# HGRN block: intra-block score product and its causal copy over the 128-token block

A Trainium2 kernel in Tile, reviewed for correctness before it was run.

## The reference

~~~python
import jax, jax.numpy as jnp
from jax import lax
import numpy as np
D_MODEL = 1024
BATCH = 1
SEQ = 4096
DEPTH = 1
ATTN_WIDTH = D_MODEL // 2
HGRN_WIDTH = D_MODEL - ATTN_WIDTH
MIX_WIDTH = ATTN_WIDTH + HGRN_WIDTH
ATTN_HEAD_DIM = 64
ATTN_HEADS = ATTN_WIDTH // ATTN_HEAD_DIM
HGRN_EXPAND = 128
HGRN_HEADS = HGRN_WIDTH // HGRN_EXPAND
DILATED_PATTERNS = ((128, 1), (512, 4), (2048, 16))
ATTN_BLOCK = 128
ROPE_THETA = 500000.0
ROPE_DIMS = ATTN_HEAD_DIM // 4
HGRN_CHUNK = 64
NORM_EPS = 1e-6
IN_COLS = 4 * ATTN_WIDTH + 4 * HGRN_WIDTH
kernel_name = "hymba_dilated_attn_hgrn2_hybrid"
def _rmsnorm(x, w):
    xf = x.astype(jnp.float32)
    y = xf * lax.rsqrt(jnp.mean(xf * xf, axis=-1, keepdims=True) + NORM_EPS)
    return (y * w.astype(jnp.float32)).astype(x.dtype)
def _head_rmsnorm(o, w, n_heads):
    b, s, width = o.shape
    oh = o.reshape(b, s, n_heads, width // n_heads)
    oh = oh * lax.rsqrt(jnp.mean(oh * oh, axis=-1, keepdims=True) + NORM_EPS)
    return oh.reshape(b, s, width) * w.astype(jnp.float32)
def _partial_rotary(t, positions):
    half = ROPE_DIMS // 2
    inv_freq = ROPE_THETA ** (-jnp.arange(half, dtype=jnp.float32) * (2.0 / ROPE_DIMS))
    ang = positions.astype(jnp.float32)[..., None] * inv_freq
    cos = jnp.cos(ang)[:, :, None, :]
    sin = jnp.sin(ang)[:, :, None, :]
    t = t.astype(jnp.float32)
    t1, t2, rest = t[..., :half], t[..., half:ROPE_DIMS], t[..., ROPE_DIMS:]
    return jnp.concatenate([t1 * cos - t2 * sin, t2 * cos + t1 * sin, rest], axis=-1)
def _dilated_window_attn(q, k, v, window, dilation):
    b, h, s, e = q.shape
    span = window // dilation
    sub_len = s // dilation
    n_blk = -(-sub_len // ATTN_BLOCK)
    pad = n_blk * ATTN_BLOCK - sub_len
    def to_blocks(t):
        t = t.reshape(b, h, sub_len, dilation, e).transpose(0, 1, 3, 2, 4)
        t = jnp.pad(t, ((0, 0), (0, 0), (0, 0), (0, pad), (0, 0)))
        return t.reshape(b, h, dilation, n_blk, ATTN_BLOCK, e)
    def with_prev(t):
        prev = jnp.concatenate([jnp.zeros_like(t[:, :, :, :1]), t[:, :, :, :-1]], axis=3)
        return jnp.concatenate([prev, t], axis=4)
    qb, kb, vb = to_blocks(q), to_blocks(k), to_blocks(v)
    kw, vw = with_prev(kb), with_prev(vb)
    scores = jnp.einsum('bhrnqe,bhrnke->bhrnqk', qb, kw) * (e ** -0.5)
    qi = jnp.arange(ATTN_BLOCK)[:, None]
    kj = jnp.arange(2 * ATTN_BLOCK)[None, :]
    dist = ATTN_BLOCK + qi - kj
    band = (dist >= 0) & (dist <= span)
    first = (jnp.arange(n_blk) == 0)[:, None, None]
    mask = band[None] & ~(first & (kj < ATTN_BLOCK)[None])
    scores = jnp.where(mask, scores, -jnp.inf)
    m = jnp.max(scores, axis=-1)
    p = jnp.exp(scores - m[..., None])
    l = jnp.sum(p, axis=-1)
    o = jnp.einsum('bhrnqk,bhrnke->bhrnqe', p, vw)
    def from_blocks(t):
        tail = t.shape[5:]
        t = t.reshape(b, h, dilation, n_blk * ATTN_BLOCK, *tail)[:, :, :, :sub_len]
        t = jnp.moveaxis(t, 2, 3)
        return t.reshape(b, h, s, *tail)
    return from_blocks(o), from_blocks(m), from_blocks(l)
def _longnet_mixture(q, k, v):
    outs = [_dilated_window_attn(q, k, v, w, d) for (w, d) in DILATED_PATTERNS]
    m_all = jnp.stack([o[1] for o in outs], axis=0)
    m_top = jnp.max(m_all, axis=0)
    wts = jnp.exp(m_all - m_top)
    num = sum(wts[i][..., None] * outs[i][0] for i in range(len(outs)))
    den = sum(wts[i] * outs[i][2] for i in range(len(outs)))
    return num / den[..., None]
def _hgrn2_chunked(q, k, v, log_f):
    b, h, s, e = q.shape
    ev = v.shape[-1]
    nc = s // HGRN_CHUNK
    rs = lambda t: t.reshape(b, h, nc, HGRN_CHUNK, t.shape[-1])
    q, k, v, log_f = rs(q), rs(k), rs(v), rs(log_f)
    cum = jnp.cumsum(log_f, axis=3)
    last = cum[:, :, :, -1:]
    q_dec = q * jnp.exp(cum)
    k_inv = k * jnp.exp(-cum)
    k_end = k * jnp.exp(last - cum)
    causal = jnp.tril(jnp.ones((HGRN_CHUNK, HGRN_CHUNK), dtype=bool))
    att = jnp.where(causal, jnp.einsum('bhnte,bhnse->bhnts', q_dec, k_inv), 0.0)
    o_intra = jnp.einsum('bhnts,bhnsv->bhntv', att, v)
    chunk_decay = jnp.exp(last[:, :, :, 0])
    def step(state, xs):
        qd, ke, vc, dec = xs
        o = jnp.einsum('bhte,bhev->bhtv', qd, state)
        state = dec[..., None] * state + jnp.einsum('bhte,bhtv->bhev', ke, vc)
        return state, o
    xs = (jnp.moveaxis(q_dec, 2, 0), jnp.moveaxis(k_end, 2, 0),
          jnp.moveaxis(v, 2, 0), jnp.moveaxis(chunk_decay, 2, 0))
    state0 = jnp.zeros((b, h, e, ev), jnp.float32)
    _, o_inter = lax.scan(step, state0, xs)
    o = o_intra + jnp.moveaxis(o_inter, 0, 2)
    return o.reshape(b, h, s, ev)
def setup_inputs(seed: int = 0) -> dict:
    key = jax.random.key(seed)
    ks = jax.random.split(key, 10)
    x = jax.random.normal(ks[0], (BATCH, SEQ, D_MODEL), jnp.float32)
    offset = jax.random.randint(ks[1], (BATCH, 1), 0, 4096, dtype=jnp.int32)
    positions = (offset + jnp.arange(SEQ, dtype=jnp.int32)[None, :]).astype(jnp.int32)
    w_in = jax.random.normal(ks[2], (DEPTH, D_MODEL, IN_COLS), jnp.float32) * D_MODEL ** -0.5
    w_out = jax.random.normal(ks[3], (DEPTH, MIX_WIDTH, D_MODEL), jnp.float32) * MIX_WIDTH ** -0.5
    mix_norm_w = 1.0 + 0.02 * jax.random.normal(ks[4], (DEPTH, D_MODEL), jnp.float32)
    attn_out_norm_w = 1.0 + 0.02 * jax.random.normal(ks[5], (DEPTH, ATTN_WIDTH), jnp.float32)
    hgrn_out_norm_w = 1.0 + 0.02 * jax.random.normal(ks[6], (DEPTH, HGRN_WIDTH), jnp.float32)
    hgrn_lb_raw = 0.1 * jax.random.normal(ks[7], (DEPTH + 1, HGRN_WIDTH), jnp.float32)
    final_norm_w = 1.0 + 0.02 * jax.random.normal(ks[8], (D_MODEL,), jnp.float32)
    return {"x": x, "positions": positions, "w_in": w_in, "w_out": w_out,
            "mix_norm_w": mix_norm_w, "attn_out_norm_w": attn_out_norm_w,
            "hgrn_out_norm_w": hgrn_out_norm_w, "hgrn_lb_raw": hgrn_lb_raw,
            "final_norm_w": final_norm_w}
def reference(x, positions, w_in, w_out, mix_norm_w, attn_out_norm_w,
              hgrn_out_norm_w, hgrn_lb_raw, final_norm_w):
    b, s, _ = x.shape
    f32 = jnp.float32
    lower_bounds = jnp.cumsum(jax.nn.softmax(hgrn_lb_raw.astype(f32), axis=0), axis=0)
    split_at = [ATTN_WIDTH * i for i in range(1, 5)] + \
               [4 * ATTN_WIDTH + HGRN_WIDTH * i for i in range(1, 4)]
    for layer in range(DEPTH):
        hn = _rmsnorm(x, mix_norm_w[layer])
        proj = hn @ w_in[layer]
        aq, ak, av, ag, hq, hf, hi, hg = jnp.split(proj, split_at, axis=-1)
        aq = _partial_rotary(aq.reshape(b, s, ATTN_HEADS, ATTN_HEAD_DIM), positions)
        ak = _partial_rotary(ak.reshape(b, s, ATTN_HEADS, ATTN_HEAD_DIM), positions)
        av = av.reshape(b, s, ATTN_HEADS, ATTN_HEAD_DIM).astype(f32)
        bhse = lambda t: t.transpose(0, 2, 1, 3)
        attn = _longnet_mixture(bhse(aq), bhse(ak), bhse(av))
        attn = attn.transpose(0, 2, 1, 3).reshape(b, s, ATTN_WIDTH)
        lb = lower_bounds[layer]
        f = lb + (1.0 - lb) * jax.nn.sigmoid(hf.astype(f32))
        hkey = 1.0 - f
        hquery = jax.nn.silu(hq.astype(f32))
        hh = lambda t: t.reshape(b, s, HGRN_HEADS, HGRN_EXPAND).transpose(0, 2, 1, 3)
        rec = _hgrn2_chunked(hh(hquery), hh(hkey), hh(hi.astype(f32)), hh(jnp.log(f)))
        rec = rec.transpose(0, 2, 1, 3).reshape(b, s, HGRN_WIDTH)
        y_attn = _head_rmsnorm(attn, attn_out_norm_w[layer], ATTN_HEADS) * jax.nn.silu(ag.astype(f32))
        y_hgrn = _head_rmsnorm(rec, hgrn_out_norm_w[layer], HGRN_HEADS) * jax.nn.silu(hg.astype(f32))
        mixed = jnp.concatenate([y_attn, y_hgrn], axis=-1).astype(x.dtype)
        x = x + mixed @ w_out[layer]
    return _rmsnorm(x, final_norm_w)
_first_inputs = setup_inputs
def setup_inputs(seed=0):
    import zlib
    import numpy as np
    out = dict(_first_inputs(seed))
    spreads = {}
    factors = {}
    for name, (base, spread) in spreads.items():
        noise = np.random.default_rng([zlib.crc32(name.encode()), seed]).standard_normal(out[name].shape)
        drawn = base * np.exp(spread * noise) if base else spread * noise
        out[name] = __import__('jax').numpy.asarray(drawn.astype(out[name].dtype))
    for name, factor in factors.items():
        out[name] = (out[name] * factor).astype(out[name].dtype)
    return out
_narrow_inputs = setup_inputs
def setup_inputs(seed=0):
    out = dict(_narrow_inputs(seed))
    wider = {'mix_norm_w': 3.6,
     'attn_out_norm_w': 8.65,
     'hgrn_out_norm_w': 8.59,
     'hgrn_lb_raw': 12.0,
     'final_norm_w': 3.37}
    for name, times in wider.items():
        mean = out[name].mean()
        out[name] = (mean + times * (out[name] - mean)).astype(out[name].dtype)
    return out
_drawn_inputs = setup_inputs
def setup_inputs(seed=0):
    import zlib
    import numpy as np
    out = dict(_drawn_inputs(seed))
    spreads = {}
    factors = {}
    for name, (base, spread) in spreads.items():
        noise = np.random.default_rng([zlib.crc32(name.encode()), seed]).standard_normal(out[name].shape)
        drawn = base * np.exp(spread * noise) if base else spread * noise
        out[name] = __import__('jax').numpy.asarray(drawn.astype(out[name].dtype))
    for name, factor in factors.items():
        out[name] = (out[name] * factor).astype(out[name].dtype)
    return out
~~~

## The kernel before

This version passed the check below.

~~~python
from contextlib import ExitStack
import numpy as np
import concourse.bacc as bacc
import concourse.bass as bass
import concourse.tile as tile
from concourse import mybir
from concourse._compat import with_exitstack
from concourse.bass_utils import run_bass_kernel_spmd
F32 = mybir.dt.float32
F32R = mybir.dt.float32r
I32 = mybir.dt.int32
U8 = mybir.dt.uint8
AF = mybir.ActivationFunctionType
ALU = mybir.AluOpType
AX = mybir.AxisListType
PSUM = bass.MemoryType.PSUM
DRAM = bass.MemoryType.DRAM
S = 4096
D = 1024
NB = 32
KT = 8
NH = 8
EPS = 1e-6
NEG = -1e30
TWO_PI = 6.283185307179586
C1 = 6.28125
C2 = float(np.float32(1.9353071795e-03))
C3 = TWO_PI - C1 - C2
MAGIC = 12582912.0
BIG = 1.0e19
ORDER = ["A0", "A1", "A2", "A3", "H0", "H1", "H2", "H3"]
def cols(t, r, d, j, n, p=slice(None)):
    a = r + d * 128 * j
    return t[p, a : a + d * (128 * n - 1) + 1 : d]
@with_exitstack
def layer(ctx: ExitStack, tc: tile.TileContext, x, xT, xP, pos, w_in, w_out, nw, anw, hnw, lbraw, fnw,
          ident_in, mask_in, trih_in, invf_in, out):
    nc = tc.nc
    V, A, G, T = nc.vector, nc.scalar, nc.gpsimd, nc.tensor
    dma = nc.sync.dma_start
    const = ctx.enter_context(tc.tile_pool(name="const", bufs=1))
    dram = ctx.enter_context(tc.tile_pool(name="scratch", bufs=1, space=DRAM))
    ps_p = ctx.enter_context(tc.tile_pool(name="ps_p", bufs=2, space=PSUM))
    ps_t = ctx.enter_context(tc.tile_pool(name="ps_t", bufs=3, space=PSUM))
    ps_o = ctx.enter_context(tc.tile_pool(name="ps_o", bufs=1, space=PSUM))
    ps_h = ctx.enter_context(tc.tile_pool(name="ps_h", bufs=1, space=PSUM))
    qk_d = [dram.tile([128, 4, S], F32, name=f"qk_d{p}") for p in range(4)]
    v_d = [dram.tile([S, 2, 128], F32, name=f"v_d{p}") for p in range(4)]
    sg_d = dram.tile([S, 512], F32, name="sg_d")
    y_d = dram.tile([S, D], F32, name="y_d")
    ml_d = dram.tile([NH, 2, 2, S], F32, name="ml_d")
    omlb_d = dram.tile([1, 512], F32, name="omlb_d")
    rstd_d = dram.tile([1, S], F32, name="rstd_d")
    ident = const.tile([128, 128], F32, name="ident")
    mask = const.tile([128, 256], F32, name="mask")
    trih = const.tile([128, 128], F32, name="trih")
    caus = const.tile([128, 128], U8, name="caus")
    nwt = const.tile([128, KT], F32, name="nwt")
    nnwt = const.tile([128, KT], F32, name="nnwt")
    mid = ExitStack()
    wp = mid.enter_context(tc.tile_pool(name="wp", bufs=8))
    xp = mid.enter_context(tc.tile_pool(name="xp", bufs=2))
    one = ExitStack()
    p1p = one.enter_context(tc.tile_pool(name="p1p", bufs=4))
    rcos = const.tile([128, NB, 8], F32, name="rcos")
    rsin = const.tile([128, NB, 8], F32, name="rsin")
    ssq = const.tile([128, NB], F32, name="ssq")
    rstd = const.tile([128, NB], F32, name="rstd")
    nrstd = const.tile([128, NB], F32, name="nrstd")
    dma(nwt, nw)
    V.tensor_scalar(nnwt, nwt, -1.0, None, op0=ALU.mult)
    def rotary_tables():
        su = p1p
        pt = su.tile([128, NB], I32, name="pt", bufs=1)
        pf = su.tile([128, NB], F32, name="pf", bufs=1)
        inv = su.tile([128, 8], F32, name="inv", bufs=1)
        dma(pt, pos)
        dma(inv, invf_in)
        V.tensor_copy(pf, pt)
        ang = su.tile([128, NB, 8], F32, name="ang", bufs=1)
        kk = su.tile([128, NB, 8], F32, name="kk", bufs=1)
        wrap = su.tile([128, NB, 8], F32, name="wrap", bufs=1)
        G.tensor_tensor(ang, pf.unsqueeze(2).to_broadcast([128, NB, 8]), inv.unsqueeze(1).to_broadcast([128, NB, 8]),
                        op=ALU.mult)
        G.tensor_scalar(kk, ang, 1.0 / TWO_PI, MAGIC, op0=ALU.mult, op1=ALU.add)
        G.tensor_scalar(kk, kk, MAGIC, None, op0=ALU.subtract)
        for c in (C1, C2, C3):
            V.scalar_tensor_tensor(ang, kk, -c, ang, op0=ALU.mult, op1=ALU.add)
        lim = 3.1415925
        G.tensor_scalar(kk, ang, TWO_PI / 4, None, op0=ALU.add)
        G.tensor_scalar(wrap, kk, TWO_PI / 2, -TWO_PI, op0=ALU.is_gt, op1=ALU.mult)
        G.tensor_tensor(kk, kk, wrap, op=ALU.add)
        for t in (ang, kk):
            G.tensor_scalar(t, t, lim, -lim, op0=ALU.min, op1=ALU.max)
        A.activation(rsin, ang, AF.Sin)
        A.activation(rcos, kk, AF.Sin)
    def constants():
        for t, src in ((ident, ident_in), (mask, mask_in), (trih, trih_in)):
            dma(t, src)
        V.tensor_scalar(caus, trih, 0.0, None, op0=ALU.is_gt)
    def lower_bounds():
        lb = p1p.tile([4, 2, 128], F32, name="lb", bufs=1)
        mx = p1p.tile([4, 128], F32, name="lbm", bufs=1)
        dma(lb, lbraw.rearrange("t (h e) -> h t e", h=4))
        V.tensor_max(mx, lb[:, 0], lb[:, 1])
        for t in range(2):
            V.tensor_sub(lb[:, t], lb[:, t], mx)
        A.activation(lb, lb, AF.Exp)
        V.tensor_add(mx, lb[:, 0], lb[:, 1])
        V.reciprocal(mx, mx)
        V.tensor_mul(mx, mx, lb[:, 1])
        dma(omlb_d.rearrange("o (h e) -> (o h) e", h=4), mx)
    def rsqrt(pool, u, n, scale, eps, tag):
        m = pool.tile([128, n], F32, name=tag + "m")
        V.tensor_scalar(m, u, scale, eps, op0=ALU.mult, op1=ALU.add)
        r = pool.tile([128, n], F32, name=tag + "r")
        A.activation(r, m, AF.Ln)
        A.activation(r, r, AF.Exp, scale=-0.5)
        q = pool.tile([128, n], F32, name=tag + "q")
        V.tensor_mul(q, r, r)
        V.tensor_mul(q, q, m)
        V.tensor_scalar(q, q, -0.5, 1.5, op0=ALU.mult, op1=ALU.add)
        V.tensor_mul(r, r, q)
        return r
    def after(i, j):
        tc.add_manual_dep(i.ins, j.ins.name, mybir.DependencyInfo(mybir.DependencyClass.NoSync, mybir.DependencyReason.DATA),
                          reason="order of accumulation groups in a bank")
    def fetch_w(g, k, rp, tag, bufs):
        raw = rp.tile([128, 512], F32, name=tag, bufs=bufs)
        dma(raw, w_in[g, k])
        return raw
    def load_w(g, wp, n, rp, tag, bufs, raws=()):
        for k in range(KT):
            raw = raws[k] if k < len(raws) else fetch_w(g, k, rp, tag, bufs)
            hi = wp.tile([128, 512], F32R, name="whi", bufs=n)
            lo = wp.tile([128, 512], F32R, name="wlo", bufs=n)
            if ORDER[g][0] == "H":
                parts = ((slice(0, 128), nnwt), (slice(128, 512), nwt))
            else:
                parts = ((slice(0, 512), nwt),)
            for c, s in parts:
                A.activation(hi[:, c], raw[:, c], AF.Copy, scale=s[:, k : k + 1])
                V.scalar_tensor_tensor(lo[:, c], raw[:, c], s[:, k : k + 1], hi[:, c].bitcast(F32),
                                       op0=ALU.mult, op1=ALU.subtract)
            yield hi, lo
    def load_x(b, lo_eng):
        res = []
        with tc.high_priority():
            for h in range(2):
                raw = xp.tile([128, 512], F32, name="raw", bufs=3)
                dma(raw, xT[b, :, h * 512 : (h + 1) * 512])
                hi = xp.tile([128, 512], F32R, name="xhi", bufs=4)
                lo = xp.tile([128, 512], F32R, name="xlo", bufs=4)
                A.activation(hi, raw, AF.Copy)
                lo_eng.tensor_tensor(lo, raw, hi.bitcast(F32), op=ALU.subtract)
                res.append((hi, lo))
        return res
    def project(X, W):
        ps = ps_p.tile([128, 512], F32, name="proj")
        for k in range(KT):
            hi, lo = X[k // 4]
            c = slice((k % 4) * 128, (k % 4 + 1) * 128)
            whi, wlo = W[k]
            T.matmul(ps, hi[:, c], whi, start=(k == 0), stop=False)
            T.matmul(ps, hi[:, c], wlo, start=False, stop=False)
            T.matmul(ps, lo[:, c], whi, start=False, stop=(k == KT - 1))
        return ps
    def load_pair(t):
        res = []
        with tc.high_priority():
            for q in range(4):
                raw = xp.tile([128, 512], F32, name="raw", bufs=3)
                dma(raw, xP[t, :, q * 512 : (q + 1) * 512])
                hi = xp.tile([128, 512], F32R, name="xhi", bufs=4)
                lo = xp.tile([128, 512], F32R, name="xlo", bufs=4)
                A.activation(hi, raw, AF.Copy)
                G.tensor_tensor(lo, raw, hi.bitcast(F32), op=ALU.subtract)
                res.append((hi, lo))
        return res
    def accumulate(groups):
        first = None
        for k in range(KT):
            for g, (o, pairs) in enumerate(groups):
                for n, (l, r) in enumerate(pairs(k)):
                    m = T.matmul(o, l, r, start=first is None, stop=(k == KT - 1 and g == len(groups) - 1 and n == 2))
                    if first is None:
                        first = m
                    elif k == 0 and n == 0:
                        after(m, first)
    def project_T(X, W):
        ps = ps_p.tile([128, 512], F32, name="proj")
        def pairs(c):
            def f(k):
                xs = slice(k % 2 * 256, k % 2 * 256 + 256)
                (xh, xl), (wh, wl) = X[k // 2], W[k]
                return (wh[:, c], xh[:, xs]), (wh[:, c], xl[:, xs]), (wl[:, c], xh[:, xs])
            return f
        accumulate([(ps[:, 256 * n : 256 * (n + 1)], pairs(slice(128 * n, 128 * (n + 1)))) for n in range(2)])
        return ps
    def project_N(X, W):
        ps = ps_p.tile([128, 512], F32, name="proj")
        def pairs(n):
            def f(k):
                a = k % 2 * 256 + n * 128
                xs, c = slice(a, a + 128), slice(256, 512)
                (xh, xl), (wh, wl) = X[k // 2], W[k]
                return (xh[:, xs], wh[:, c]), (xh[:, xs], wl[:, c]), (xl[:, xs], wh[:, c])
            return f
        accumulate([(ps[:, 256 * n : 256 * (n + 1)], pairs(n)) for n in range(2)])
        return ps
    def row_sums(b):
        s2 = p1p.tile([128, 2], F32, name="s2")
        for h in range(2):
            xr = xp.tile([128, 512], F32, name="raw", bufs=3)
            dma(xr, x[b * 128 : (b + 1) * 128, h * 512 : (h + 1) * 512])
            A.activation(xr, xr, AF.Square, accum_out=s2[:, h : h + 1])
        V.tensor_add(ssq[:, b : b + 1], s2[:, 0:1], s2[:, 1:2])
    def row_stats(b):
        r = rsqrt(p1p, ssq[:, b : b + 1], 1, 1.0 / D, EPS, "rs")
        V.tensor_copy(rstd[:, b : b + 1], r)
        V.tensor_scalar(nrstd[:, b : b + 1], r, -1.0, None, op0=ALU.mult)
    def sigm(e):
        V.tensor_scalar(e, e, BIG, 1.0, op0=ALU.min, op1=ALU.add)
        A.activation(e, e, AF.Ln)
        A.activation(e, e, AF.Exp, scale=-1.0)
    def attn_rows(pool, p, b, ps, gv, pt_):
        bs = slice(b * 128, (b + 1) * 128)
        rt = pool.tile([128, 512], F32, name="rt")
        A.activation(rt, ps, AF.Copy, scale=rstd[:, b : b + 1])
        t2 = pool.tile([128, 4, 16], F32, name="rot")
        c = rt[:, 0:256].rearrange("p (q e) -> p q e", q=4)
        sn = rsin[:, b : b + 1, :].to_broadcast([128, 4, 8])
        V.scalar_tensor_tensor(t2[:, :, 0:8], c[:, :, 8:16], -1.0, sn, op0=ALU.mult, op1=ALU.mult)
        V.tensor_mul(t2[:, :, 8:16], c[:, :, 0:8], sn)
        c4 = c[:, :, 0:16].rearrange("p q (h e) -> p q h e", h=2)
        V.tensor_mul(c4, c4, rcos[:, b : b + 1, :].unsqueeze(1).to_broadcast([128, 4, 2, 8]))
        V.tensor_add(c[:, :, 0:16], c[:, :, 0:16], t2)
        hl = pool.tile([128, 2, 128], F32R, name="hl")
        rv = rt[:, 256:384].rearrange("p (q e) -> p q e", q=2)
        V.tensor_copy(hl[:, :, 0:64], rv)
        G.tensor_tensor(hl[:, :, 64:128], rv, hl[:, :, 0:64].bitcast(F32), op=ALU.subtract)
        dma(v_d[p][bs], hl.bitcast(F32))
        for q in range(2):
            T.transpose(pt_[:, q * 128 : (q + 1) * 128], rt[:, q * 128 : (q + 1) * 128], ident)
        st = pool.tile([128, 4, 128], F32R, name="stk")
        sf = st.rearrange("p n c -> p (n c)")
        A.activation(sf[:, 0:256], pt_, AF.Copy)
        V.tensor_sub(sf[:, 256:512], pt_, sf[:, 0:256].bitcast(F32))
        dma(qk_d[p][:, :, bs], st.bitcast(F32))
        e = pool.tile([128, 128], F32, name="sg")
        A.activation(e, rt[:, 384:512], AF.Exp, scale=-1.0)
        sigm(e)
        V.tensor_mul(e, e, rt[:, 384:512])
        V.tensor_mul(e, e, gv)
        dma(sg_d[bs, p * 128 : (p + 1) * 128], e)
    hst = {}
    def load_vec(pool, name):
        p = int(name[1])
        c = slice(p * 128, (p + 1) * 128)
        v0 = pool.tile([128, 128], F32, name="gv0" + name[0], bufs=3 if name[0] == "A" else 2)
        dma(v0, (anw if name[0] == "A" else hnw)[:, c].partition_broadcast(128))
        if name[0] == "A":
            return v0
        v1 = pool.tile([128, 2], F32, name="gv1", bufs=2)
        dma(v1[:, 0:1], omlb_d[:, c].rearrange("o c -> c o"))
        V.tensor_scalar(v1[:, 1:2], v1[:, 0:1], -1.0, None, op0=ALU.mult)
        return v0, v1
    def hgrn_gates(t, ps):
        omlb, nomlb = hvec[1][:, 0:1], hvec[1][:, 1:2]
        rb = hp.tile([128, 256], F32, name="hrb", bufs=2)
        dma(rb, rstd_d[:, t * 256 : (t + 1) * 256].partition_broadcast(128))
        z = hp.tile([128, 2, 256], F32, name="hz", bufs=1)
        e = hp.tile([128, 2, 256], F32, name="he", bufs=1)
        V.tensor_tensor(z, ps.rearrange("p (a c) -> p a c", a=2), rb.unsqueeze(1).to_broadcast([128, 2, 256]), op=ALU.mult)
        A.activation(e, z, AF.Exp, scale=-1.0)
        sigm(e)
        G.tensor_tensor(z[:, 1], z[:, 1], e[:, 1], op=ALU.mult)
        cum = hp.tile([128, 256], F32, name="hcum", bufs=1)
        A.activation(cum, e[:, 0], AF.Ln, scale=nomlb, bias=1.0)
        V.tensor_tensor_scan(cum, keep, cum, 0.0, op0=ALU.mult, op1=ALU.add)
        half = hp.tile([128, 2], F32, name="hhalf", bufs=1)
        V.tensor_scalar(half, cum[:, 127:256:128], 0.5, None, op0=ALU.mult)
        for n in range(2):
            c = slice(128 * n, 128 * (n + 1))
            V.tensor_scalar(cum[:, c], cum[:, c], half[:, n : n + 1], None, op0=ALU.subtract)
        ea = hp.tile([128, 256], F32, name="hea", bufs=2)
        A.activation(ea, cum, AF.Exp)
        A.activation(cum, cum, AF.Exp, scale=-1.0)
        qd = hp.tile([128, 256], F32, name="hqd", bufs=2)
        G.tensor_tensor(qd, z[:, 1], ea, op=ALU.mult)
        kd = hp.tile([128, 256], F32, name="hkd", bufs=2)
        V.scalar_tensor_tensor(kd, e[:, 0], omlb, cum, op0=ALU.mult, op1=ALU.mult)
        return qd, kd, ea
    def hgrn_values(t, ps):
        n0 = 2 * t % 4
        if n0 == 0:
            hst["gv"] = hp.tile([128, 4, 256], F32, name="hgv", bufs=2)
            hst["ss"] = hp.tile([128, 4], F32, name="hss", bufs=2)
        gv = hst["gv"][:, n0 : n0 + 2]
        for n in range(2):
            b = 2 * t + n
            A.activation(gv[:, n], ps[:, 256 * n : 256 * (n + 1)], AF.Copy, scale=rstd[:, b : b + 1])
        e = hp.tile([128, 2, 128], F32, name="heg", bufs=1)
        A.activation(e, gv[:, :, 0:128], AF.Exp, scale=-1.0)
        sigm(e)
        G.tensor_tensor(gv[:, :, 0:128], gv[:, :, 0:128], e, op=ALU.mult)
        G.tensor_tensor(gv[:, :, 0:128], gv[:, :, 0:128], hvec[0].unsqueeze(1).to_broadcast([128, 2, 128]), op=ALU.mult)
    def hgrn_block(hh, b, qd, kd, g):
        st = hst
        vo = st["gv"][:, b % 4, 128:256]
        p = ps_h.tile([128, 512], F32, name=f"hp{b % 2 + 1}")
        T.matmul(p[0:64, 0:128], kd[:, 0:64], qd, start=True, stop=True)
        T.matmul(p[64:128, 64:128], kd[:, 64:128], qd[:, 64:128], start=True, stop=True)
        T.transpose(p[:, 384:512], kd, ident)
        k = hp.tile([128, 128], F32, name="hk", bufs=2)
        A.activation(k, p[:, 384:512], AF.Copy)
        att = atts[b % 2]
        V.copy_predicated(att[0:64, :], caus[0:64, :], p[0:64, 0:128])
        V.copy_predicated(att[64:128, 64:128], caus[64:128, 64:128], p[64:128, 64:128])
        kv = T.matmul(p[:, 128:256], k, vo, start=True, stop=True)
        po = p[:, 256:384]
        o1 = T.matmul(po, att, vo, start=True, stop=(b == 0))
        after(o1, kv)
        if b > 0:
            sp = hp.tile([128, 128], F32, name="hs", bufs=2)
            V.tensor_scalar(sp, st["R"], st["g"], g, op0=ALU.mult, op1=ALU.mult)
            T.matmul(po, qd, sp, start=False, stop=True)
        R = hp.tile([128, 128], F32, name="hR", bufs=2)
        if b > 0:
            V.tensor_add(R, p[:, 128:256], sp)
        else:
            V.tensor_copy(R, p[:, 128:256])
        st["R"], st["g"] = R, g
        A.activation(vo, po, AF.Copy)
        sq = hp.tile([128, 128], F32, name="hsq", bufs=1)
        A.activation(sq, vo, AF.Square, accum_out=st["ss"][:, b % 4 : b % 4 + 1])
        if b % 4 == 3:
            r = rsqrt(hp, st["ss"], 4, 1.0 / 128, EPS, "hr")
            gv = st["gv"]
            for i in range(4):
                V.scalar_tensor_tensor(gv[:, i, 128:256], gv[:, i, 128:256], r[:, i : i + 1], gv[:, i, 0:128],
                                       op0=ALU.mult, op1=ALU.mult)
            b0 = b - 3
            dma(y_d[b0 * 128 : (b0 + 4) * 128, 512 + hh * 128 : 512 + (hh + 1) * 128].rearrange("(i p) c -> p i c", p=128),
                gv[:, :, 128:256])
    def load_qk(h, c0, n):
        cs = slice(c0, c0 + n)
        qk = qk_d[h // 2][64 * (h % 2) : 64 * (h % 2) + 64]
        for t, u0, u1 in ((K1, 1, 3), (Q1, 0, 0), (Q2, 2, 2)):
            dma(t[0:64, cs].bitcast(F32), qk[:, u0, cs])
            dma(t[64:128, cs].bitcast(F32), qk[:, u1, cs])
    def score(h, d, r, j0, ml, loc):
        ps = ps_t.tile([128, 512], F32, name="att")
        pt = tp.tile([128, 512], F32, name="pt", bufs=5)
        off = 0
        parts = []
        for j in (j0, j0 + 1):
            nk = 2 if j else 1
            o = ps[:, off : off + 128 * nk]
            ks = (r, d, j - nk + 1, nk)
            T.matmul(o, cols(Q1, r, d, j, 1), cols(K1, *ks), start=True, stop=False)
            T.matmul(o, cols(Q2, r, d, j, 1), cols(K1, *ks), start=False, stop=True)
            parts.append((j, nk, o, off))
            off += 128 * nk
        for j, nk, o, off in parts:
            if d == 1:
                m, l = ml[:, 0, j, 2:3], ml[:, 1, j, 2:3]
            else:
                c = j * d + r
                m, l = ml[:, 0, c : c + 1], ml[:, 1, c : c + 1]
            p_ = pt[:, off : off + 128 * nk]
            V.tensor_tensor_reduce(out=p_, in0=o, in1=mask[:, 256 - 128 * nk : 256], scale=-0.125, scalar=3e38,
                                   op0=ALU.add, op1=ALU.min, accum_out=m)
            A.activation(p_, p_, AF.Exp, scale=-1.0, bias=m, accum_out=l)
            for k in range(nk):
                loc[(j - nk + 1 + k, j)] = pt[:, off + 128 * k : off + 128 * (k + 1)]
    def flip(d, j0, nb, loc):
        units = [(k, q) for k in (j0, j0 + 1) for q in (k, k + 1) if q < nb]
        w = 128 * len(units)
        ps = ps_t.tile([128, 512], F32, name="att")
        for n, u in enumerate(units):
            T.transpose(ps[:, n * 128 : (n + 1) * 128], loc[u], ident)
        ph = tp.tile([128, 512], F32R, name="ph", bufs=4)
        pl = tp.tile([128, 512], F32R, name="pl", bufs=4)
        A.activation(ph[:, :w], ps[:, :w], AF.Copy)
        V.tensor_sub(pl[:, :w], ps[:, :w], ph[:, :w].bitcast(F32))
        return {u: (ph, pl, n * 128) for n, u in enumerate(units)}
    def weigh(seq, out):
        po = ps_o.tile([128, 512], F32, name="po")
        steps = [(v, pp[:, o : o + 128 * n], c, n) for (v, (ph, pl, o), c, n) in seq for pp in (ph, pl)]
        for s, (v, rh, c, n) in enumerate(steps):
            T.matmul(po[:, 128 * c : 128 * (c + n)], v, rh, start=(s == 0), stop=(s == len(steps) - 1))
        return po
    def other(po, o, c=slice(0, 512)):
        t = tp.tile([128, 512], F32, name="pot", bufs=2)
        A.activation(t[o : o + 64, c], po[64 - o : 128 - o, c], AF.Copy)
        return t[o : o + 64, c]
    def exchange(h, di, ml, nat):
        d = (16, 4)[di]
        md = ml_d[h, di]
        for q in range(2):
            dma(md[q].rearrange("(b i r) -> i b r", i=128, r=d), ml[:, q, :].rearrange("i (b r) -> i b r", r=d))
        mr = tp.tile([32, 2, 128], F32, name="mr", bufs=1)
        dma(mr, md.rearrange("q (b i) -> b q i", i=128))
        return mr
    def arrive(di, mr, nat):
        ps = ps_t.tile([128, 2, 32], F32, name="att")
        for q in range(2):
            T.transpose(ps[:, q], mr[:, q], ident[0:32, 0:32])
        V.tensor_copy(nat[:, :, :, di], ps)
    def head(h):
        p, i = h // 2, h % 2
        nat = tp.tile([128, 2, NB, 3], F32, name="nat", bufs=2)
        pend = []
        for di, d in enumerate((16, 4, 1)):
            nb = NB // d
            sv = v_d[p].rearrange("(j p r) q c -> p r j q c", p=128, r=d)
            ml = nat if d == 1 else tp.tile([128, 2, NB], F32, name="ml", bufs=2)
            loc = {}
            ready = []
            for r in range(d):
                loc[r] = {}
                for j in range(0, nb, 2):
                    ready.append(("s", r, j))
            flips = [(r, j, min(j + 2, nb - 2)) for r in range(d) for j in range(0, nb, 2)]
            fl, carry, grp = {}, None, []
            vh = None
            for n in range(len(ready) + 2):
                if n < len(ready):
                    _, r, j = ready[n]
                    score(h, d, r, j, ml, loc[r])
                    yield 1.0
                done = n - 2
                while flips and flips[0][0] * (nb // 2) + flips[0][2] // 2 <= done:
                    r, j, _ = flips.pop(0)
                    first = (j % 4 == 0) if d != 16 else (r % 2 == 0)
                    if first:
                        vh = tp.tile([128, 4, 128], F32R, name="vh", bufs=3)
                        if d == 16:
                            for n2 in range(2):
                                dma(vh[:, 2 * n2 : 2 * n2 + 2].bitcast(F32), sv[:, r + n2, :, i, :])
                        else:
                            dma(vh.bitcast(F32), sv[:, r, j : j + 4, i, :])
                        fl = {}
                    f = flip(d, j, nb, loc[r])
                    fl.update({(r,) + u: x for u, x in f.items()})
                    yield 1.0
                    if first:
                        continue
                    if d == 16:
                        r0 = r - 1
                        seq = [(vh[:, 2 * n2], fl[(r0 + n2, 0, 0)], 2 * n2, 2) for n2 in range(2)]
                        seq += [(vh[:, 2 * n2 + 1], fl[(r0 + n2, 1, 1)], 2 * n2 + 1, 1) for n2 in range(2)]
                        po = weigh(seq, None)
                        pv = po.rearrange("p (r u) -> p r u", r=2)
                        V.tensor_tensor(OA[0:64].rearrange("p (u r) -> p r u", r=16)[:, r0 : r0 + 2, :],
                                        pv[0:64], other(po, 0).rearrange("p (r u) -> p r u", r=2), op=ALU.add)
                        yield 1.0
                        continue
                    j0 = j - 2
                    if j0 == 0:
                        carry = None
                    seq = [(vh[:, n2], fl[(r, j0 + n2, j0 + n2)], n2, 2) for n2 in (0, 2, 1)]
                    seq.append((vh[:, 3], fl[(r, j0 + 3, j0 + 3)], 3, 1))
                    if carry is not None:
                        seq.append(carry + (0, 1))
                    po = weigh(seq, None)
                    if j0 + 4 < nb:
                        carry = (vh[:, 3], fl[(r, j0 + 3, j0 + 4)])
                    if d == 4:
                        V.tensor_tensor(cols(OA, r, 4, j0, 4, slice(64, 128)), po[64:128], other(po, 64), op=ALU.add)
                        yield 1.0
                        continue
                    g = j0 // 4
                    if g % 2 == 0:
                        o1 = tp.tile([128, 512], F32, name="o1", bufs=2)
                    c1 = slice(256 * (g % 2), 256 * (g % 2 + 1))
                    for e, c in ((0, slice(0, 256)), (64, slice(256, 512))):
                        V.tensor_tensor(o1[e : e + 64, c1], po[e : e + 64, c], other(po, e, c), op=ALU.add)
                    if h + 1 < NH and g:
                        load_qk(h + 1, 512 * (g - 1), 512)
                        if g == 7:
                            load_qk(h + 1, 512 * g, 512)
                    yield 1.0
                    if g % 2:
                        yield from finish(h, 4 * (g - 1), o1, nat)
                if di and n == 3:
                    arrive(di - 1, pend.pop(), nat)
            if d != 1:
                pend.append(exchange(h, di, ml, nat))
    def finish(h, b0, o1, nat):
        bs = slice(b0 * 128, (b0 + 8) * 128)
        sg = tp.tile([128, 8, 64], F32, name="sgt", bufs=1)
        dma(sg, sg_d[bs, 64 * h : 64 * h + 64].rearrange("(i p) c -> p i c", p=128))
        nm, ls = nat[:, 0, b0 : b0 + 8], nat[:, 1, b0 : b0 + 8]
        top = tp.tile([128, 8], F32, name="top", bufs=1)
        V.tensor_reduce(top, nm, axis=AX.X, op=ALU.min)
        wt = tp.tile([128, 8, 3], F32, name="wt", bufs=1)
        V.tensor_sub(wt, top.unsqueeze(2).to_broadcast([128, 8, 3]), nm)
        A.activation(wt, wt, AF.Exp)
        dw = tp.tile([128, 8, 3], F32, name="dw", bufs=1)
        V.tensor_mul(dw, wt, ls)
        den = tp.tile([128, 8], F32, name="den", bufs=1)
        V.reduce_sum(den, dw, axis=AX.X)
        V.tensor_mul(den, den, den)
        pr = tp.tile([128, 8, 3, 64], F32, name="pr", bufs=1)
        for u in range(4):
            ps = ps_t.tile([128, 2, 3, 64], F32, name="att")
            b = u // 2 * 4 + u % 2
            for n in range(2):
                c = slice((b0 + b + 2 * n) * 128, (b0 + b + 2 * n + 1) * 128)
                T.transpose(ps[:, n, 0:2].rearrange("p a b -> p (a b)"), OA[:, c], ident)
            T.transpose(ps[:, :, 2], o1[:, u * 128 : (u + 1) * 128], ident)
            bs2 = slice(b, b + 3, 2)
            V.tensor_tensor(pr[:, bs2], ps, wt[:, bs2].unsqueeze(3).to_broadcast([128, 2, 3, 64]), op=ALU.mult)
            yield 1.0
        num = tp.tile([128, 8, 64], F32, name="num", bufs=1)
        G.tensor_tensor(num, pr[:, :, 0], pr[:, :, 1], op=ALU.add)
        G.tensor_tensor(num, num, pr[:, :, 2], op=ALU.add)
        sq = pr[:, :, 0]
        A.activation(sq, num, AF.Square)
        ss = tp.tile([128, 8], F32, name="nss", bufs=1)
        V.reduce_sum(ss, sq, axis=AX.X)
        V.scalar_tensor_tensor(ss, den, 64 * EPS, ss, op0=ALU.mult, op1=ALU.add)
        r = rsqrt(tp, ss, 8, 1.0 / 64, 0.0, "nr")
        G.tensor_tensor(num, num, r.unsqueeze(2).to_broadcast([128, 8, 64]), op=ALU.mult)
        G.tensor_tensor(num, num, sg, op=ALU.mult)
        dma(y_d[bs, 64 * h : 64 * h + 64].rearrange("(i p) c -> p i c", p=128), num)
        yield 0.5
    HEAD_COST = 48 * 2 + 24 + 4 * 4.5
    def attention():
        for c0 in range(0, S, 1024):
            load_qk(0, c0, 1024)
            yield 0.0
        for h in range(NH):
            yield from head(h)
    def take(budget):
        while budget > 0 and queue:
            c = next(queue[0], None)
            if c is None:
                queue.pop(0)
            else:
                budget -= c
        return budget
    w1 = one.enter_context(tc.tile_pool(name="w1", bufs=8))
    W4 = [[], [], []]
    for n, t in enumerate(load_w(0, wp, 8, p1p, "wraw", 4)):
        W4[0].append(t)
        if n == 0:
            X = load_x(0, G)
            rotary_tables()
    ps0 = project(X, W4[0])
    row_sums(0)
    X1 = load_x(1, V)
    raws = [fetch_w(1, k, p1p, "wraw", 4) for k in range(4)]
    constants()
    gv = [load_vec(p1p, n) for n in ORDER[:3]]
    tc.strict_bb_all_engine_barrier()
    A.preload_act_table_set("natural_log_exp_and_others")
    def rows(g, b, ps):
        attn_rows(p1p, g, b, ps, gv[g], ps_t.tile([128, 256], F32, name="att"))
    with tc.high_priority():
        row_stats(0)
    rows(0, 0, ps0)
    for g in range(3):
        if g:
            W4[g] = list(load_w(g, w1, 16, p1p, "wraw", 4, raws if g == 1 else ()))
            rows(g, 0, project(X, W4[g]))
        ps0 = project(X1, W4[g])
        if g == 0:
            row_sums(1)
            row_stats(1)
        rows(g, 1, ps0)
    X = load_x(2, G)
    for b in range(2, NB):
        row_sums(b)
        row_stats(b)
        Xn = load_x(b + 1, G) if b + 1 < NB else None
        for g in range(3):
            rows(g, b, project(X, W4[g]))
        X = Xn
        if b == 5:
            lower_bounds()
    one.close()
    two = ExitStack()
    big = two.enter_context(tc.tile_pool(name="big", bufs=1))
    tp = two.enter_context(tc.tile_pool(name="tp", bufs=2))
    Q1 = big.tile([128, S], F32R, name="Q1")
    K1 = big.tile([128, S], F32R, name="K1")
    Q2 = big.tile([128, S], F32R, name="Q2")
    OA = big.tile([128, S], F32, name="OA")
    queue = [attention()]
    HOLD = 5
    rate = NH * HEAD_COST / (5 * NB - HOLD)
    left = 0.0
    W = list(load_w(3, wp, 8, xp, "raw", 3))
    X = load_x(0, G)
    with tc.tile_pool(name="p1b", bufs=2) as p1b:
        pr_ = ps_h.tile([128, 512], F32, name="hp1")
        T.transpose(pr_[0:32, 0:128], rstd, ident)
        rr = p1b.tile([32, 128], F32, name="rr", bufs=1)
        V.tensor_copy(rr, pr_[0:32, 0:128])
        dma(rstd_d.rearrange("o (b p) -> (o b) p", p=128), rr)
        gv3 = load_vec(p1b, ORDER[3])
        for b in range(NB):
            Xn = load_x(b + 1, G) if b + 1 < NB else None
            attn_rows(p1b, 3, b, project(X, W), gv3, ps_h.tile([128, 256], F32, name="hp1"))
            X = Xn
            if b < 4:
                next(queue[0])
            if b >= HOLD:
                left = take(left + rate)
    three = ExitStack()
    hp = three.enter_context(tc.tile_pool(name="hp", bufs=1))
    atts = []
    for i in range(2):
        t = hp.tile([128, 128], F32, name=f"att{i}", bufs=1)
        V.memset(t, 0.0)
        atts.append(t)
    keep = hp.tile([128, 256], F32, name="keep", bufs=1)
    V.memset(keep, 1.0)
    V.memset(keep[:, 0:256:128], 0.0)
    W = list(load_w(4, wp, 8, xp, "raw", 3))
    X = load_pair(0)
    for g in range(4, 8):
        hvec = load_vec(hp, ORDER[g])
        for t in range(NB // 2):
            qd, kd, ea = hgrn_gates(t, project_T(X, W))
            hgrn_values(t, project_N(X, W))
            if (g, t) != (7, NB // 2 - 1):
                X = load_pair((t + 1) % (NB // 2))
            for n in range(2):
                c = slice(128 * n, 128 * (n + 1))
                hgrn_block(g - 4, 2 * t + n, qd[:, c], kd[:, c], ea[:, 128 * n + 127 : 128 * n + 128])
                left = take(left + rate)
        if g < 7:
            W = list(load_w(g + 1, wp, 8, xp, "raw", 3))
    def fetch_wo(n, k, rp, tag, bufs):
        raw = rp.tile([128, 512], F32, name=tag, bufs=bufs)
        dma(raw, w_out[k * 128 : (k + 1) * 128, n * 512 : (n + 1) * 512])
        return raw
    def split_wo(raw, hi, lo):
        A.activation(hi, raw, AF.Copy)
        V.tensor_sub(lo, raw, hi.bitcast(F32))
        return hi, lo
    def load_y(b):
        res = []
        for hf in range(2):
            yt = xp.tile([128, 512], F32, name="raw", bufs=3)
            dma(yt, y_d[b * 128 : (b + 1) * 128, hf * 512 : (hf + 1) * 512])
            pt_ = ps_h.tile([128, 512], F32, name=f"hp{hf + 1}")
            for k in range(4):
                c = slice(k * 128, (k + 1) * 128)
                T.transpose(pt_[:, c], yt[:, c], ident)
            hi = xp.tile([128, 512], F32R, name="xhi", bufs=4)
            lo = xp.tile([128, 512], F32R, name="xlo", bufs=4)
            A.activation(hi, pt_, AF.Copy)
            V.tensor_sub(lo, pt_, hi.bitcast(F32))
            res.append((hi, lo))
        return res
    WO = [[], []]
    for k in range(KT):
        raw = fetch_wo(0, k, xp, "raw", 3)
        WO[0].append(split_wo(raw, wp.tile([128, 512], F32R, name="whi", bufs=8), wp.tile([128, 512], F32R, name="wlo", bufs=8)))
    three.close()
    fp = two.enter_context(tc.tile_pool(name="fp", bufs=2))
    raws = [fetch_wo(1, k, fp, "woraw", 4) for k in range(4)]
    fnwt = fp.tile([128, D], F32, name="fnwt", bufs=1)
    dma(fnwt, fnw.partition_broadcast(128))
    take(10 ** 9)
    Y = [load_y(0), load_y(1)]
    ps0 = [project(Y[0], WO[0]), project(Y[1], WO[0])]
    w1hi = big.tile([128, S], F32R, name="w1hi", tag="Q1")
    w1lo = big.tile([128, S], F32R, name="w1lo", tag="K1")
    xr4 = big.tile([128, S], F32, name="xr4", tag="Q2")
    for k in range(KT):
        raw = raws[k] if k < 4 else fetch_wo(1, k, fp, "woraw", 4)
        c = slice(k * 512, (k + 1) * 512)
        WO[1].append(split_wo(raw, w1hi[:, c], w1lo[:, c]))
    xrs = {}
    def residual(b, n, ps):
        if b not in xrs:
            xrs[b] = xr4[:, b % 4 * D : (b % 4 + 1) * D]
            dma(xrs[b], x[b * 128 : (b + 1) * 128, :])
        cn = slice(n * 512, (n + 1) * 512)
        V.tensor_add(xrs[b][:, cn], ps, xrs[b][:, cn])
    def final_norm(b):
        xr = xrs.pop(b)
        ss = fp.tile([128, 2], F32, name="fss")
        for n in range(2):
            sq = fp.tile([128, 512], F32, name="fsq")
            A.activation(sq, xr[:, n * 512 : (n + 1) * 512], AF.Square, accum_out=ss[:, n : n + 1])
        V.tensor_add(ss[:, 0:1], ss[:, 0:1], ss[:, 1:2])
        r = rsqrt(fp, ss[:, 0:1], 1, 1.0 / D, EPS, "fr")
        V.scalar_tensor_tensor(xr, xr, r, fnwt, op0=ALU.mult, op1=ALU.mult)
        dma(out[b * 128 : (b + 1) * 128, :], xr)
    for b in range(2):
        residual(b, 0, ps0[b])
    for b in range(2):
        residual(b, 1, project(Y[b], WO[1]))
        final_norm(b)
    Yn = load_y(2)
    for b in range(2, NB):
        Yb, Yn = Yn, load_y(b + 1) if b + 1 < NB else None
        for n in range(2):
            residual(b, n, project(Yb, WO[n]))
        final_norm(b)
    two.close()
    mid.close()
def kernel(x, positions, w_in, w_out, mix_norm_w, attn_out_norm_w, hgrn_out_norm_w, hgrn_lb_raw, final_norm_w):
    f = np.float32
    xs = np.ascontiguousarray(x[0])
    xT = np.ascontiguousarray(xs.reshape(NB, 128, KT, 128).transpose(0, 3, 2, 1)).reshape(NB, 128, D)
    idx = []
    for name in ORDER:
        p = int(name[1])
        if name[0] == "A":
            for t in range(4):
                idx.append(np.arange(128) + 512 * t + 128 * p)
        else:
            for t in (1, 0, 3, 2):
                idx.append(np.arange(128) + 2048 + 512 * t + 128 * p)
    idx = np.concatenate(idx)
    w = np.ascontiguousarray(w_in[0][:, idx].reshape(KT, 128, 8, 512).transpose(2, 0, 1, 3))
    i = np.arange(128)
    t1 = np.where(i[:, None] <= i[None, :], 0.0, NEG).astype(f)
    t2 = np.where(i[:, None] >= i[None, :], 0.0, NEG).astype(f)
    arrays = {
        "x": xs,
        "xT": xT,
        "xP": np.ascontiguousarray(xs.reshape(NB // 2, 256, KT, 128).transpose(0, 3, 2, 1)).reshape(NB // 2, 128, 2 * D),
        "pos": np.ascontiguousarray(positions[0].reshape(NB, 128).T),
        "w_in": w,
        "w_out": np.ascontiguousarray(w_out[0]),
        "nw": np.ascontiguousarray(mix_norm_w[0].reshape(KT, 128).T),
        "anw": np.ascontiguousarray(attn_out_norm_w[0].reshape(1, 512)),
        "hnw": np.ascontiguousarray(hgrn_out_norm_w[0].reshape(1, 512)),
        "lbraw": np.ascontiguousarray(hgrn_lb_raw),
        "fnw": np.ascontiguousarray(final_norm_w.reshape(1, D)),
        "ident_in": np.eye(128, dtype=f),
        "mask_in": np.concatenate([t1, t2], axis=1),
        "trih_in": ((i[:, None] <= i[None, :]) - 0.5).astype(f),
        "invf_in": np.tile((f(500000.0) ** (-np.arange(8, dtype=f) * f(0.125))).astype(f), (128, 1)),
    }
    nc = bacc.Bacc("TRN2", target_bir_lowering=False, num_devices=1)
    args = [nc.dram_tensor(n, a.shape, mybir.dt.from_np(a.dtype), kind="ExternalInput").ap() for n, a in arrays.items()]
    o = nc.dram_tensor("out", (S, D), F32, kind="ExternalOutput").ap()
    with tile.TileContext(nc, schedule_with_timeline_sim=True) as tc:
        layer(tc, *args, o)
    r = run_bass_kernel_spmd(nc, [arrays], core_ids=[0])
    return r.results[0]["out"].reshape(1, S, D)
~~~

## The change

The intra-block scores of the HGRN recurrence are formed by one 128x128 matmul of `kd` against `qd`, in place of two matmuls that cover only the parts the causal mask can keep. One `copy_predicated` under `caus` then moves the causal half into the zeroed `att` tile. This removes one TensorE and one VectorE instruction per block, and the streamed columns drop from 192 to 128. The kept values are meant to be the same as before.

~~~diff
--- before.py
+++ after.py
@@ -308,16 +308,14 @@
     def hgrn_block(hh, b, qd, kd, g):
         st = hst
         vo = st["gv"][:, b % 4, 128:256]
         p = ps_h.tile([128, 512], F32, name=f"hp{b % 2 + 1}")
-        T.matmul(p[0:64, 0:128], kd[:, 0:64], qd, start=True, stop=True)
-        T.matmul(p[64:128, 64:128], kd[:, 64:128], qd[:, 64:128], start=True, stop=True)
+        T.matmul(p[:, 0:128], kd, qd, start=True, stop=True)
         T.transpose(p[:, 384:512], kd, ident)
         k = hp.tile([128, 128], F32, name="hk", bufs=2)
         A.activation(k, p[:, 384:512], AF.Copy)
         att = atts[b % 2]
-        V.copy_predicated(att[0:64, :], caus[0:64, :], p[0:64, 0:128])
-        V.copy_predicated(att[64:128, 64:128], caus[64:128, 64:128], p[64:128, 64:128])
+        V.copy_predicated(att, caus, p[:, 0:128])
         kv = T.matmul(p[:, 128:256], k, vo, start=True, stop=True)
         po = p[:, 256:384]
         o1 = T.matmul(po, att, vo, start=True, stop=(b == 0))
         after(o1, kv)
~~~

## The check

The check is the build for the chip, then a run in the instruction-level simulator with its race detector on. The run must end, and the outputs must be finite and agree with the reference within bounds. The ways it can end:

A. it passes
B. a data race: two accesses to the same memory (SBUF, PSUM or DRAM) that nothing orders, a PSUM bank conflict among them
C. a semaphore race: a wait that different increments can meet, or an increment or clear that is not ordered with a wait and can change what the wait sees
D. deadlock or hang: instructions wait on each other for ever, whether the build finds the cycle, the simulator stops, or the run times out
E. NaN or inf turns up in an output or on the way
F. wrong values: finite, but they differ from the reference by more than the check allows
G. a read of memory that was never written or still holds another tile's data, or an access out of bounds
H. the build refuses the kernel: no space, an operand or instruction that the hardware rules do not allow, or a check of the builder such as low-precision accumulation
I. the chip stops the program with an error

## The review, before the run

**What changes in memory.** `p[:, 0:128]` is now written on all four quadrants. Before, `p[64:128, 0:64]` was neither written nor read. That region is now computed, and the predicated copy reads it.

**Orders and banks.**
- `p` is one 2 KiB bank. The score product, `kv`, `po` and the transpose use the disjoint columns 0:128, 128:256, 256:384 and 384:512.
- The only open accumulation is `o1` followed by `T.matmul(po, qd, sp, start=False, stop=True)`. `after(o1, kv)` keeps the `start=True` of `kv` out of it. The score matmul precedes `o1` through `att`, and the transpose precedes `kv` through `k`. The single start matmul clears the same quadrants as the old pair, so this is safe.
- PE writes and the VectorE and ScalarE reads in this bank get their waits from Tile. Slots and tags do not change, so no new cycle appears.
- `atts[b % 2]` is rewritten two blocks later, after `o1` of block b-2 has read it. Tile orders that access.

**Shapes and operand rules.** `kd` and `qd` are [128, 128] fp32 slices, and the output is 128 fp32 columns. `copy_predicated` has one PSUM input, and its SBUF operands start at partition 0. This is legal.

**Mask.** `trih` is `(i <= j) - 0.5` and `caus` is `trih > 0`. Rows 64:128 by columns 0:64 are all zero in `caus`, so `att` keeps its memset zero there. The selected elements are the same as before, so `att` stays finite if the copy is a true select.

**Numerics, the place to trust least.** `hgrn_gates` centres the cumulative log decay by half of its end value. It then forms `ea = exp(cum)` and `exp(-cum)`. The score for key s and query t sums `k_s q_t exp(cum_t - cum_s)` over channels. For s <= t the exponent is at most 0. For s > t it is positive and grows with s - t.

- The old first matmul had s < 64, so s > t reached a distance of at most 63. The second was confined to 64:128, again at most 63.
- The new matmul reaches distance 127, at s = 127 and t = 0.

The inputs decide how large that is. `hgrn_lb_raw` has spread 0.1 and is widened by 12, giving 1.2 per row. The logit of `lb` therefore has spread about 1.7, and several of the 512 channels have `lb` near 0.02.

`hf` is close to a unit normal per token, so the mean of log f there is about -0.81 + 0.03 = -0.77 per step. Over 127 steps this gives about -98, with a spread of about 6. Channels with `lb` near 0.05 still reach about -93.

fp32 overflows at about exp(88.7). With k near 0.5 and |q| near 0.2 the product loses only about 2.3 in the exponent. One term is then about exp(96), which is inf. Four heads times 32 blocks with several such channels each make this all but certain.

Each factor alone is finite: `qd` and `kd` are near exp(50), so nothing trips earlier. Since `q` is a silu it can be negative, and opposite infinities in the sum give NaN.

At distance 63 the exponent is about 49, or about 62 at three spreads. The old split was therefore safe. The split cost 192 streamed columns instead of 128 plus an extra copy, so its evident purpose was to skip this corner.

With unwidened lower bounds (`lb` near 0.5, about -0.3 per step) the full product would have stayed finite.

The predicate hides the bad corner from `att`, so outputs probably stay right. The inf or NaN is nevertheless written to `p` and read by `V.copy_predicated(att, caus, p[:, 0:128])`. A simulator that checks operands for finite values stops there. If only the outputs are checked, the change passes; that is the main doubt.

Chances: A 0.15, B 0.01, C 0.01, D 0.01, E 0.78, F 0.01, G 0.01, H 0.01, I 0.01.

Forecast: E

## The result

The version produced NaN or inf.

~~~text
NonfiniteError: hp1_10729 has 298 nonfinite elements, 1.81884765625%
~~~

## Why

The fault is the single score product over the whole block:

`T.matmul(p[:, 0:128], kd, qd, start=True, stop=True)`

Row s and column t of this product sum, over the 128 channels, key times query times exp(cum_t - cum_s). `hgrn_gates` builds the factors as exp(cum) and exp(-cum), after subtracting half of each block's end value. For these inputs the centring keeps `kd` and `qd` finite, but it cancels in the product. Only the difference cum_t - cum_s remains.

`cum` falls along the block because every log f is negative. For s <= t the exponent is at most 0. For s > t it is positive and grows with s - t, and fp32 overflows near exp(88.7). A channel with a small lower bound loses about 0.77 per step on average. That gives about 49 at distance 63, about 80 at distance 104 and about 98 at distance 127. Products far below the diagonal can therefore be inf, and opposite signs of the query can turn a sum into NaN.

The message fits this. 298 is exactly 1.81884765625% of 16384, so the array that was checked has 128 x 128 elements. A corner holding every pair with s - t >= 104 has 24·25/2 = 300 elements, close to 298. Overflow from that distance on needs at least about 0.85 per step, somewhat above the average. This match supports the explanation but does not prove it, since the positions are not printed.

Inside `hgrn_block`, `hp1` is the tile of even b. Four column slices of that tile are 128 x 128: the score, `kv`, `po` and the transpose of `kd`. The last three were computed in the same way before, and that version passed. `po` takes in `att`, whose kept elements come from the same causal pairs as before. The score slice is the one whose contents changed.

Before the change, two matmuls avoided the far corner. The first used only `kd[:, 0:64]`, and the second used only positions 64 to 127 on both sides. Either way a pair with s > t was at most 63 apart. The region `p[64:128, 0:64]`, where s - t runs from 1 to 127, was neither computed nor read.

The copy, `V.copy_predicated(att, caus, p[:, 0:128])`, does not create the values. `caus` is zero wherever s > t, so the copy should leave such elements out of `att`. The nonfinite data sit in an intermediate array, and the message says nothing about the output.

No repair is shown. The direct one is to restore the two matmuls and the two copies, which gives back the version that passed. Both halves should go back together. With only the copies restored, the nonfinite scores would still be written to `p`. With only the matmuls restored, the full-width copy would read `p[64:128, 0:64]`, which this tile would not have written.

The restoration removes the overflow for this check's inputs. It does not bound it for all inputs, because pairs up to 63 apart in the masked half are still computed. A steeper decay, near 1.4 per step, could overflow there too.

The evidence does not settle which head or block failed first, whether the elements were inf or NaN, or whether the matmul's result or the copy's operand raised the error.

## On a chip

Probably only the checker objects: by the code the nonfinite scores lie only where `caus` is zero, so a true select keeps them out of `att`. The Trainium skill's PSUM page says a first matmul of a group overwrites its output, so the next score product in that bank, with `start=True`, would replace them. Nothing shown measures how the predicated copy treats masked inf or NaN on a chip.

## The review in hindsight

The review was right. The deciding step was to write the score as `k_s q_t exp(cum_t - cum_s)`, which shows that the centring cancels, and then to compare the largest distance with s > t in the old slices (63) and in the new product (127). It put numbers on both from the widened `hgrn_lb_raw` and set them against the fp32 limit.

It also separated `att`, which a true select keeps finite, from `p`, which does not stay finite, and saw that the verdict hung on whether intermediate arrays are checked. The message names an `hp1` tile, which is that case.

One phrase is loose. "Four heads times 32 blocks with several such channels each" follows a count of several channels with `lb` near 0.02 among all 512, which is about one per head. Several per head holds only for the wider group near 0.05. The conclusion does not depend on it.

## What to carry to other kernels

When a masked product is widened to a full tile, work out the values in the part the mask discards. A mask applied after the product does not stop overflow in the product. Where a decay is split into exp(cum) and exp(-cum), centring halves the largest exponent among the factors but not that of their product, so compare the longest distance on the growing side, times the steepest decay per step, with about 88 for fp32, and check the factors too. Extra instructions that cover only parts of a tile may be keeping that distance short.
